# A change to a kernel

A Trainium2 kernel in raw Bass. Each change is traced through the code before it is run; then its result is given, and at the end why.

## The inputs

From the reference program:

~~~python
D_MODEL = 1024
BATCH = 1
SEQ = 1024
DEPTH = 1
DEC_BATCH = 1
DEC_SEQ = 32
PAST_LEN = 128
CHUNK = 64
HEAD_DIM = 64
CONV_DIM = 256
CONV_K = 3
FOX_HEADS = 8
FOX_DIM = FOX_HEADS * HEAD_DIM
MEM_HEADS = 4
MEM_DIM = MEM_HEADS * HEAD_DIM
N_MEM = 256
MIX_DIM = CONV_DIM + FOX_DIM + MEM_DIM
IN_COLS = 3 * CONV_DIM + 3 * FOX_DIM + FOX_HEADS + MEM_DIM
D_FF = 2816
Q_BLOCK = 128
EPS = 1e-6
F32 = jnp.float32
kernel_name = 'hybrid_streaming_conv_fox_memory_step'
_drawn_inputs = setup_inputs
def setup_inputs(seed: int = 0) -> dict:
    key = jax.random.key(seed)
    ks = jax.random.split(key, 32)
    def nrm(k, shape, scale=1.0):
        return jax.random.normal(k, shape, F32) * scale
    def gain(k, n):
        return 1.0 + 0.02 * jax.random.normal(k, (DEPTH, n), F32)
    return {
        'x_prompt': nrm(ks[0], (BATCH, SEQ, D_MODEL)),
        'x_sample': nrm(ks[1], (DEC_BATCH, DEC_SEQ, D_MODEL)),
        'cache_fox_k': nrm(ks[2], (DEPTH, DEC_BATCH, PAST_LEN, FOX_HEADS, HEAD_DIM)),
        'cache_fox_v': nrm(ks[3], (DEPTH, DEC_BATCH, PAST_LEN, FOX_HEADS, HEAD_DIM)),
        'cache_fox_logf': jax.nn.log_sigmoid(2.0 + nrm(ks[4], (DEPTH, DEC_BATCH, PAST_LEN, FOX_HEADS), 0.5)),
        'state_conv': nrm(ks[5], (DEPTH, DEC_BATCH, CONV_K - 1, CONV_DIM)),
        'cache_mem_k': nrm(ks[6], (DEPTH, DEC_BATCH, N_MEM, MEM_HEADS, HEAD_DIM)),
        'cache_mem_v': nrm(ks[7], (DEPTH, DEC_BATCH, N_MEM, MEM_HEADS, HEAD_DIM)),
        'mem_prompt': nrm(ks[8], (BATCH, N_MEM, D_MODEL)),
        'norm_ffn1': gain(ks[9], D_MODEL),
        'w_ffn1_gate': nrm(ks[10], (DEPTH, D_MODEL, D_FF), D_MODEL ** -0.5),
        'w_ffn1_up': nrm(ks[11], (DEPTH, D_MODEL, D_FF), D_MODEL ** -0.5),
        'w_ffn1_down': nrm(ks[12], (DEPTH, D_FF, D_MODEL), D_FF ** -0.5),
        'norm_mix': gain(ks[13], D_MODEL),
        'w_in': nrm(ks[14], (DEPTH, D_MODEL, IN_COLS), D_MODEL ** -0.5),
        'b_forget': 2.0 + nrm(ks[15], (DEPTH, FOX_HEADS), 0.5),
        'conv_w': nrm(ks[16], (DEPTH, CONV_K, CONV_DIM), CONV_K ** -0.5),
        'conv_b': nrm(ks[17], (DEPTH, CONV_DIM), 0.02),
        'q_norm_fox': gain(ks[18], HEAD_DIM),
        'k_norm_fox': gain(ks[19], HEAD_DIM),
        'q_norm_mem': gain(ks[20], HEAD_DIM),
        'k_norm_mem': gain(ks[21], HEAD_DIM),
        'norm_mem': gain(ks[22], D_MODEL),
        'w_mem_kv': nrm(ks[23], (DEPTH, D_MODEL, 2 * MEM_DIM), D_MODEL ** -0.5),
        'w_out': nrm(ks[24], (DEPTH, MIX_DIM, D_MODEL), MIX_DIM ** -0.5),
        'norm_ffn2': gain(ks[25], D_MODEL),
        'w_ffn2_gate': nrm(ks[26], (DEPTH, D_MODEL, D_FF), D_MODEL ** -0.5),
        'w_ffn2_up': nrm(ks[27], (DEPTH, D_MODEL, D_FF), D_MODEL ** -0.5),
        'w_ffn2_down': nrm(ks[28], (DEPTH, D_FF, D_MODEL), D_FF ** -0.5),
        'norm_final': gain(ks[29], D_MODEL),
    }
def setup_inputs(seed=0):
    import zlib
    import numpy as np
    out = dict(_drawn_inputs(seed))
    spreads = {}
    factors = {'cache_fox_logf': 33.176,
     'norm_ffn1': 4.687,
     'conv_b': 34.477,
     'q_norm_fox': 48.733,
     'k_norm_fox': 7.917,
     'q_norm_mem': 8.0,
     'k_norm_mem': 11.071,
     'norm_mem': 2.786,
     'norm_ffn2': 7.963,
     'norm_final': 8.569,
     'state_conv': 3.53}
    for name, (base, spread) in spreads.items():
        noise = np.random.default_rng([zlib.crc32(name.encode()), seed]).standard_normal(out[name].shape)
        drawn = base * np.exp(spread * noise) if base else spread * noise
        out[name] = __import__('jax').numpy.asarray(drawn.astype(out[name].dtype))
    for name, factor in factors.items():
        out[name] = (out[name] * factor).astype(out[name].dtype)
    return out
~~~

## The kernel

This version passes the check below. Parts that the changes do not touch are left out, as marked.

~~~python
import concourse.bass as bass
import concourse.mybir as mybir
from concourse.alu_op_type import AluOpType as ALU
from contextlib import ExitStack, nullcontext
F32 = mybir.dt.float32
F32R = mybir.dt.float32r
BF16 = mybir.dt.bfloat16
ACT = mybir.ActivationFunctionType
AX = mybir.AxisListType
P = 128
EPS = 1e-6
MASKED = -1e30
EXP_LN_SET = "natural_log_exp_and_others"
SILU_SET = "silu_and_others"
def hybrid_step(nc, i, o):
    D = i["x_prompt"].shape[2]
    SEQ = i["x_prompt"].shape[1]
    DEC = i["x_sample"].shape[1]
    PAST = i["cache_fox_k"].shape[2]
    NMEM = i["mem_prompt"].shape[1]
    DFF = i["w_ffn1_gate"].shape[2]
    HD = i["q_norm_fox"].shape[1]
    CONV = i["state_conv"].shape[3]
    FH = i["b_forget"].shape[1]
    FOX = FH * HD
    MEM = i["w_mem_kv"].shape[2] // 2
    T = SEQ + DEC
    KT = D // P
    PAIR = P // HD
    CHUNKS = [(0, 384), (384, 384), (768, T - 768)]
    CN = 384
    TILES = [(t * P, min(P, T - t * P)) for t in range((T + P - 1) // P)]
    NT = len(TILES)
    PT = SEQ // P
    NF = DFF // (2 * P)
    KEYS = SEQ + PAST + DEC
# ... lines 37 to 40 left out
    SCALE = float(HD) ** -0.5
    ctx = ExitStack()
    with ctx:
        def sb(name, shape, dt=F32, scope=ctx):
            return scope.enter_context(nc.sbuf_tensor(name, shape, dt))
        def sem(name):
            return ctx.enter_context(nc.semaphore(name))
        PS = ctx.enter_context(nc.psum_tensor("banks", [P, 8 * 512], F32))
        def bank(b, n, rows=P):
            return PS[0:rows, 512 * b:512 * b + n]
# ... lines 51 to 62 left out
        onec = sb("one", [P, 1])
# ... lines 64 to 85 left out
        hf = sb("h_f32", [P, 4, CN], F32, fs)
        fs.close()
        ms_ = ExitStack()
        mixh = sb("mix_hi", [P, T], F32R, ms_)
        mixl = sb("mix_lo", [P, T], F32R, ms_)
        mixf = sb("mix_f32", [P, T], F32, ms_)
        qT = sb("qT", [P, T], F32, ms_)
        vT = sb("vT", [P, T], F32, ms_)
        hsq = sb("head_squares", [P, 2, CN], F32, ms_)
        hr0 = sb("head_r0", [P, 2, CN], F32, ms_)
        hr = sb("head_rstd", [P, CN], F32, ms_)
        cs = ExitStack()
        cin = sb("conv_in", [P, T + 4], F32, cs)
# ... lines 99 to 105 left out
        FL = sb("logf_rows", [FH, KEYS], F32, cs)
        FC = sb("F_rows", [FH, KEYS], F32, cs)
        FN = sb("minusF_rows", [FH, KEYS], F32, cs)
# ... lines 109 to 112 left out
            kT=sb("kT", [P, KEYS], F32, xs), ktok=sb("k_by_token", [P, NT, P], F32, xs),
# ... lines 114 to 124 left out
            vtok=sb("mv_by_token", [P, 2, P], F32, es), ck=sb("cache_mk", [P, 2, P], F32, es),
            cv=sb("cache_mv", [P, 2, P], F32, es), prob=sb("mprobs", [P, 2, NMEM], F32, es),
            pT=sb("mprobsT", [P, 2, NMEM], F32, es), osb=sb("mo_by_token", [P, 2, P], F32, es),
            m=sb("mrow_max", [P, 20], F32, es), b=sb("mrow_bias", [P, 20], F32, es),
            s=sb("mrow_sum", [P, 20], F32, es), r=sb("mrow_rsum", [P, 20], F32, es))
        memtok = sb("mem_by_token", [P, 2, D], F32, es)
        memsq = qT[:, 0:D]
        memf = [b[:, 0:4 * NMEM].rearrange("p (k n) -> p k n", k=4) for b in (mixf, vT)]
        memh = sb("memT_hi", [P, KT, NMEM], F32R, es)
        meml = sb("memT_lo", [P, KT, NMEM], F32R, es)
        es.close()
        ms_.close()
        negF_rows = nc.dram_tensor("negF_rows", (FH, KEYS), F32, kind="Internal").ap()
        s_const = sem("consts_made")
        s_small = sem("small_loads")
        s_smallc = sem("small_columns_ready")
        s_out = sem("outputs_stored")
        def semaphores(tag, names):
            return {n: sem(f"{tag}_{n}") for n in names.split()}
        x0 = semaphores("x0", "loaded0 loaded1 loaded2 turned copied_lo copied_hi")
        FFN = [semaphores(f"ffn{n}", "loaded_a loaded_b dloaded hi_a hi_b lo_a lo_b dhi dlo gate_done up_done silu_done "
                    "act_made act_hi act_lo down_done resid") for n in (1, 2)]
        NORM = [semaphores(f"norm{n}", "squares sums mean rough dve hi lo") for n in (1, 2, 3)]
        fg = semaphores("forget", "wloaded wsplit proj dve act past turned copied stored")
        LOOPS = {k: semaphores(k, "wloaded oloaded w_hi w_lo o_hi o_lo proj odone resid mix stored" + more)
                 for k, more in (("conv", " state_loaded act dve"), ("fox", " dve"), ("mem", ""))}
        ATT = {k: semaphores(k + "_att", "cloaded squares sums rough nrm vcopied tturned tcopied scores smax expd pturned "
# ... lines 152 to 155 left out
        ITER = {"conv": CONV // P, "fox": FOX // P, "mem": MEM // P}
        ORDER = ["conv", "fox", "mem"]
        ROW0 = {"conv": 0, "fox": CONV, "mem": CONV + FOX}
        WG = [i["w_ffn1_gate"][0], i["w_ffn2_gate"][0]]
        WU = [i["w_ffn1_up"][0], i["w_ffn2_up"][0]]
        WD = [i["w_ffn1_down"][0], i["w_ffn2_down"][0]]
# ... lines 162 to 164 left out
        def cols(w, start, n=P):
            return w.rearrange("(k p) n -> p k n", p=P)[:, :, bass.ds(start, n)]
        def repeated(eng, n):
            return nullcontext(0) if n == 1 else eng.Fori(0, n)
        wait_regs = {}
        def wait_apart(eng, sem_, value):
            if not isinstance(value, int):
                r = wait_regs.get(str(eng.engine)) or eng.alloc_register(f"wait_{eng.engine}")
                wait_regs[str(eng.engine)] = r
                eng.reg_add(r, value - 1, 1)
                value = r
            eng.wait_ge(s_const, 12)
            eng.wait_ge(sem_, value)
        def split3(eng, out, w_hi, w_lo, x_hi, x_lo, first, last):
            eng.matmul(out, w_hi, x_hi, start=first, stop=False)
            eng.matmul(out, w_hi, x_lo, start=False, stop=False)
            return eng.matmul(out, w_lo, x_hi, start=False, stop=last)
        block = ctx.enter_context(nc.Block())
        NA = 2 * NT
        UNITS = [(a // 2, a % 2) for a in range(NA)]
        FOXU = [(t, j, TILES[t][1], (t + 1) * P if t < PT else PAST + DEC) for t, j in UNITS]
        MEMU = [(t, j, TILES[t][1], NMEM) for t, j in UNITS]
        KIND = {"fox": FOXU, "mem": MEMU}
        def kblocks(kind, a):
            W = KIND[kind][a][3]
            return [(c, min(P, W - c)) for c in range(0, W, P)]
        def groups(kind, a):
            k = kblocks(kind, a)
            return [k[g:g + 4] for g in range(0, len(k), 4)]
        def turn_order(kind):
            seq = [("p", 0, g) for g in range(len(groups(kind, 0)))]
            for a in range(NA):
                if a + 1 < NA:
                    seq += [("p", a + 1, g) for g in range(len(groups(kind, a + 1)))]
                if a % 2 == 0 and a >= 2:
                    seq.append(("o", a // 2 - 1, 0))
            seq.append(("o", NT - 1, 0))
            return {x: n for n, x in enumerate(seq)}
        TURN = {k: turn_order(k) for k in ("fox", "mem")}
        NTURN = {k: len(TURN[k]) for k in TURN}
        PROJ = {"fox": [("k", 0, c) for c in range(3)] + [("q", 1, c) for c in range(3)] +
                       [("v", 2, c) for c in range(3)],
                "mem": [("q", 0, c) for c in range(3)] + [("k", 1, 0), ("v", 2, 0)]}
        PBANK = {"fox": [0, 1, 2, 3, 4, 5, 0, 1, 2], "mem": [0, 1, 2, 3, 4]}
        NORMED = {k: [n for n, u in enumerate(PROJ[k]) if u[0] != "v"] for k in PROJ}
        NV = {k: sum(u[0] == "v" for u in PROJ[k]) for k in PROJ}
        def span(kind, n):
            what, _, c = PROJ[kind][n]
            return (0, NMEM) if kind == "mem" and what != "q" else CHUNKS[c]
        def pieces(kind, n):
            what, _, c = PROJ[kind][n]
            s, w = span(kind, n)
            if what == "q":
                return [("q", s, 0, w)]
            if kind == "mem" or s + w <= SEQ:
                return [("k", s, 0, w)]
            return [("k", s, 0, SEQ - s), ("k", SEQ + PAST, SEQ - s, DEC)]
        def nrm_count(kind, m):
            return sum(3 + len(pieces(kind, n)) for n in NORMED[kind][:m + 1])
        NRM = {k: nrm_count(k, len(NORMED[k]) - 1) for k in PROJ}
        TT = {"fox": [("k", 0, 4), ("k", 4, 4), ("k", 8, 1), ("c", 0, 1), ("v", 0, 4), ("v", 4, 4), ("v", 8, 1)],
              "mem": [("k", 0, 2), ("c", 0, 2), ("v", 0, 2)]}
        NTT = {k: len(TT[k]) for k in TT}
        TTV = {k: [n for n, g in enumerate(TT[k]) if g[0] == "v"] for k in TT}
        def tile_rows(kind, t):
            return TILES[t][1] if kind == "fox" else P
        def tok_source(kind, what, t):
            n = tile_rows(kind, t)
            if what == "v":
                return vT[:, t * P:t * P + n]
            kT = (fx if kind == "fox" else mm_)["kT"]
            at = t * P if kind == "mem" or t < PT else SEQ + PAST
            return kT[:, at:at + n]
        BUF = {"fox": fx, "mem": mm_}
        CPIECES = [(0, 384, 0, 0), (384, 384, 0, 1), (768, SEQ - 768, 0, 2), (SEQ, DEC, 2, 2)]
        CBANK = [3, 4, 5, 6, 7, 0, 1, 2, 3]
        MBANK = [4, 0, 4]
        OBANK = {"conv": 4, "fox": 0, "mem": 0}
        def rsum_step(a):
            return 2 * a if a else 1
        def ocopy_step(a):
            return 2 * a + 3 if a < NA - 1 else 2 * NA
        @block.sync
        def _(sp):
            def load_x(c):
                for t in range(3 * c, 3 * c + 3):
                    s, n = TILES[t]
                    src = xp[s:s + n, :] if t < PT else xsm[:, :]
                    sp.dma_start(xtok[0:n, t, :], src).then_inc(x0[f"loaded{c}"], 16)
# ... lines 254 to 266 left out
            def load_gu(n, g, j):
                f = FFN[n]
                for half, w in enumerate((WG[n], WU[n])):
                    sp.dma_start(raw[:, 2 * j + half, :].rearrange("p (k n) -> p k n", k=KT),
                                 cols(w, g * 2 * P + j * P)).then_inc((f["loaded_a"], f["loaded_b"])[j], 16)
            def load_down(n, g):
                for j in range(2):
                    sp.dma_start(rawd[:, j, :], WD[n][bass.ds(g * 2 * P + j * P, P), :]).then_inc(FFN[n]["dloaded"], 16)
            def ffn_loads(n):
                f = FFN[n]
                load_down(n, 0)
                with repeated(sp, NF - 1) as g:
                    for j in range(2):
                        sp.wait_ge((f["lo_a"], f["lo_b"])[j], g + 1)
                        load_gu(n, g + 1, j)
                    sp.wait_ge(f["dlo"], g + 1)
                    load_down(n, g + 1)
# ... lines 284 to 288 left out
            def load_mixer(kind, it):
                L = LOOPS[kind]
                src = {"conv": [(w_in, U0), (w_in, C0), (w_in, B0)], "fox": [(w_in, K0), (w_in, Q0), (w_in, V0)],
                       "mem": [(w_in, QM0), (w_kv, 0), (w_kv, MEM)]}[kind]
                for b, (w, c) in enumerate(src):
                    sp.dma_start(raw[:, b, :].rearrange("p (k n) -> p k n", k=KT), cols(w, it * P + c))\
                      .then_inc(L["wloaded"], 16)
            def load_out(kind, it):
                sp.dma_start(raw[:, 3, :], w_out[bass.ds(it * P + ROW0[kind], P), :]).then_inc(LOOPS[kind]["oloaded"], 16)
# ... lines 298 to 305 left out
            def step_ahead(kind, it):
                L = LOOPS[kind]
                sp.wait_ge(L["w_lo"], 3 * it + 3)
                load_mixer(kind, it + 1)
            def out_ahead(kind, it):
                sp.wait_ge(LOOPS[kind]["o_lo"], it + 1)
                load_out(kind, it + 1)
            def next_loop(kind):
                prev = ORDER[ORDER.index(kind) - 1]
                n = ITER[prev]
                sp.wait_ge(LOOPS[prev]["w_lo"], 3 * n)
                load_mixer(kind, 0)
                sp.wait_ge(LOOPS[prev]["o_lo"], n)
                load_out(kind, 0)
            L = LOOPS["conv"]
# ... lines 321 to 351 left out
            def attention_io(kind, it, more):
                L, A, B = LOOPS[kind], ATT[kind], BUF[kind]
# ... lines 354 to 406 left out
        def _(pool):
# ... lines 408 to 423 left out
            def norm_sums(n, c):
                N, w = NORM[n], CHUNKS[c][1]
                pool.wait_ge(N["squares"], c + 1)
                for st, half in enumerate((4, 2)):
                    if st:
                        pool.wait_ge(N["sums"], 3 * c + st)
                    pool.tensor_tensor(nsq[:, 0:half, 0:w], nsq[:, 0:half, 0:w], nsq[:, half:2 * half, 0:w],
                                       ALU.add).then_inc(N["sums"], 1)
                pool.wait_ge(N["sums"], 3 * c + 2)
                if c:
                    pool.wait_ge(N["mean"], c)
                pool.tensor_tensor(nsum[:, 0:w], nsq[:, 0, 0:w], nsq[:, 1, 0:w], ALU.add).then_inc(N["sums"], 1)
            def gu_lo(n, g, j):
                f = FFN[n]
                pool.wait_ge((f["hi_a"], f["hi_b"])[j], g + 1)
                pool.tensor_tensor(wlo[:, 2 * j:2 * j + 2, :], raw[:, 2 * j:2 * j + 2, :],
                                   whi[:, 2 * j:2 * j + 2, :].bitcast(F32), ALU.subtract)\
                    .then_inc((f["lo_a"], f["lo_b"])[j], 1)
# ... lines 442 to 454 left out
            def ffn(n):
                with repeated(pool, NF - 1) as g:
                    ffn_group(n, g, True)
                ffn_group(n, NF - 1, False)
# ... lines 459 to 463 left out
            def w_lo(L, it, b):
                pool.tensor_tensor(wlo[:, b, :], raw[:, b, :], whi[:, b, :].bitcast(F32), ALU.subtract)\
                    .then_inc(L["w_lo"], 1)
            def o_lo(L):
                pool.tensor_tensor(wlo[:, 3, :], raw[:, 3, :], whi[:, 3, :].bitcast(F32), ALU.subtract)\
                    .then_inc(L["o_lo"], 1)
            def conv_lo(it):
                L = LOOPS["conv"]
                for b in range(3):
                    pool.wait_ge(L["w_hi"], 3 * it + b + 1)
                    w_lo(L, it, b)
                pool.wait_ge(L["o_hi"], it + 1)
                o_lo(L)
            def split_in(kind, it, before):
                L = LOOPS[kind]
                before()
                wait_apart(pool, L["wloaded"], 48 * it + 48)
                for b in range(3):
                    pool.tensor_copy(whi[:, b, :], raw[:, b, :]).then_inc(L["w_hi"], 1)
                    pool.wait_ge(L["w_hi"], 3 * it + b + 1)
                    w_lo(L, it, b)
            def split_out(kind, it, before):
                L = LOOPS[kind]
                before()
                wait_apart(pool, L["oloaded"], 16 * it + 16)
                pool.tensor_copy(whi[:, 3, :], raw[:, 3, :]).then_inc(L["o_hi"], 1)
                pool.wait_ge(L["o_hi"], it + 1)
                o_lo(L)
# ... lines 492 to 505 left out
            def used(kind, it):
                n = 9 if kind == "conv" else len(PROJ[kind])
                return lambda: pool.wait_ge(LOOPS[kind]["proj"], n * it + n)
            def out_used(kind, it):
                return lambda: pool.wait_ge(LOOPS[kind]["odone"], 24 * it + 24)
            def mix_split_conv(it):
                L = LOOPS["conv"]
                for p in range(4):
                    s, w = CPIECES[p][0:2]
                    pool.wait_ge(L["act"], 12 * it + 3 * p + 3)
                    pool.tensor_tensor(mixl[:, s:s + w], mixf[:, s:s + w], mixh[:, s:s + w].bitcast(F32),
                                       ALU.subtract).then_inc(L["mix"], 1)
            def mix_split(kind, it):
                L = LOOPS[kind]
                for t in range(NT):
                    s, w = TILES[t]
                    wait_apart(pool, ATT[kind]["pcopied"], NTURN[kind] * it + TURN[kind]["o", t, 0] + 1)
                    pool.tensor_copy(mixh[:, s:s + w], mixf[:, s:s + w]).then_inc(L["mix"], 1)
                    pool.wait_ge(L["mix"], 2 * NT * it + 2 * t + 1)
                    pool.tensor_tensor(mixl[:, s:s + w], mixf[:, s:s + w], mixh[:, s:s + w].bitcast(F32),
                                       ALU.subtract).then_inc(L["mix"], 1)
            for it in range(ITER["conv"]):
                last = it + 1 == ITER["conv"]
                mix_split_conv(it)
                if last:
                    split_in("fox", 0, used("conv", it))
                    split_out("fox", 0, out_used("conv", it))
                else:
                    conv_lo(it + 1)
            with repeated(pool, ITER["fox"] - 1) as it:
                split_in("fox", it + 1, used("fox", it))
                mix_split("fox", it)
                split_out("fox", it + 1, out_used("fox", it))
            split_in("mem", 0, used("fox", ITER["fox"] - 1))
            mix_split("fox", ITER["fox"] - 1)
            split_out("mem", 0, out_used("fox", ITER["fox"] - 1))
# ... lines 542 to 559 left out
        def _(act):
            def x_copy(t):
                s, n = TILES[t]
                act.wait_ge(x0["turned"], 2 * t + 1)
                act.activation(xT[:, 0:4, s:s + n],
                               bank(2 * (t % 2), 512).rearrange("p (k n) -> p k n", k=4)[:, :, 0:n],
                               ACT.Copy).then_inc(x0["copied_lo"], 1)
            def norm_squares(n, c, ready):
                s, w = CHUNKS[c]
                ready(c)
                if c:
                    act.wait_ge(NORM[n]["sums"], 3 * c)
                act.activation(nsq[:, :, 0:w], xT[:, :, s:s + w], ACT.Square).then_inc(NORM[n]["squares"], 1)
            def rough(sem_, at, ms, r0):
                act.activation(r0, ms, ACT.Ln, bias=epsc[0:ms.shape[0], 0:1]).then_inc(sem_, 1)
                act.wait_ge(sem_, at + 1)
                act.activation(r0, r0, ACT.Exp, scale=-0.5).then_inc(sem_, 1)
            def norm_rest(n, c):
                N = NORM[n]
                s, w = CHUNKS[c]
                act.wait_ge(N["mean"], c + 1)
                if c:
                    act.wait_ge(N["dve"], 11 * c)
                rough(N["rough"], 2 * c, bank(MBANK[n] + c, w), nr0[:, 0:w])
                for k in range(KT):
                    act.wait_ge(N["dve"], 11 * c + 3 + k + 1)
                    act.activation(hh[:, k, s:s + w], hf[:, k % 4, 0:w], ACT.Copy).then_inc(N["hi"], 1)
            def norm(n, ready):
                norm_squares(n, 0, ready)
                norm_squares(n, 1, ready)
                norm_rest(n, 0)
                norm_squares(n, 2, ready)
                norm_rest(n, 1)
                norm_rest(n, 2)
            def gu_hi(n, g, j):
                f = FFN[n]
                act.wait_ge((f["loaded_a"], f["loaded_b"])[j], 32 * g + 32)
                act.activation(whi[:, 2 * j:2 * j + 2, :], raw[:, 2 * j:2 * j + 2, :], ACT.Copy)\
                    .then_inc((f["hi_a"], f["hi_b"])[j], 1)
            def ffn_group(n, g, more):
                f = FFN[n]
                act.wait_ge(f["dloaded"], 32 * g + 32)
                act.wait_ge(f["resid"], 24 * g + 4)
                act.activation(whid[:, :, :], rawd[:, :, :], ACT.Copy).then_inc(f["dhi"], 1)
                for u in range(6):
# ... lines 605 to 613 left out
            def ffn(n):
                nc.scalar.preload_act_table_set(SILU_SET)
                with repeated(act, NF - 1) as g:
                    ffn_group(n, g, True)
                ffn_group(n, NF - 1, False)
            nc.scalar.preload_act_table_set(EXP_LN_SET)
            act.wait_ge(s_const, 12)
            def x_ready(c):
                act.wait_ge(x0["copied_lo"], 3 * c + 3)
                act.wait_ge(x0["copied_hi"], 3 * c + 3)
# ... lines 624 to 639 left out
            def conv_hi(it):
                L = LOOPS["conv"]
                act.wait_ge(L["wloaded"], 48 * it + 48)
                for b in range(3):
                    act.activation(whi[:, b, :], raw[:, b, :], ACT.Copy).then_inc(L["w_hi"], 1)
                act.wait_ge(L["oloaded"], 16 * it + 16)
                if it:
                    act.wait_ge(L["odone"], 24 * it)
                act.activation(whi[:, 3, :], raw[:, 3, :], ACT.Copy).then_inc(L["o_hi"], 1)
# ... lines 649 to 651 left out
            def conv_step(it):
                L = LOOPS["conv"]
                for p, (s, w, sh, c) in enumerate(CPIECES):
                    col = s - CHUNKS[c][0]
                    act.wait_ge(L["proj"], 9 * it + 3 * c + 1)
                    act.activation(cu[:, s:s + w], PS[:, 512 * CBANK[3 * c] + col:512 * CBANK[3 * c] + col + w],
                                   ACT.Copy).then_inc(L["act"], 1)
                    act.wait_ge(L["dve"], 16 * it + 4 * p + 1)
                    act.activation(cacc[:, s:s + w], cin[:, s + sh + 2:s + sh + 2 + w], ACT.Identity,
                                   bias=cvw[:, 3, it:it + 1], scale=cvw[:, 2, it:it + 1]).then_inc(L["act"], 1)
                    act.wait_ge(L["dve"], 16 * it + 4 * p + 4)
                    act.activation(mixh[:, s:s + w], mixf[:, s:s + w], ACT.Copy).then_inc(L["act"], 1)
# ... lines 664 to 672 left out
            def pair_step(kind, it):
                A, B, L = ATT[kind], BUF[kind], LOOPS[kind]
                NP, NM = len(PROJ[kind]), len(NORMED[kind])
# ... lines 676 to 689 left out
                for q, (what, t0, nt) in enumerate(TT[kind]):
# ... lines 691 to 693 left out
                    if what == "c":
                        at = SEQ if kind == "fox" else NMEM
                        act.activation(B["kT"][:, at:at + nt * P], src, ACT.Copy).then_inc(A["tcopied"], 1)
                    else:
                        dst = B["ktok" if what == "k" else "vtok"]
                        act.activation(dst[0:n, t0:t0 + nt, :], src.rearrange("p (t n) -> p t n", t=nt), ACT.Copy)\
                            .then_inc(A["tcopied"], 1)
                def exps(a):
                    t, j, rows, W = KIND[kind][a]
                    act.wait_ge(A["smax"], 2 * NA * it + 2 * a + 2)
                    if kind == "fox":
                        src = B["prob"][0:rows, a % 2, 0:W]
                    else:
                        src = PS[0:rows, 1024 * (a % 2):1024 * (a % 2) + W]
                        if a >= 2:
                            act.wait_ge(A["pturned"], NTURN[kind] * it + TURN[kind]["p", a - 2, 0] + 1)
                    act.activation(B["prob"][0:rows, a % 2, 0:W], src, ACT.Exp, bias=B["b"][0:rows, a:a + 1],
                                   accum_out=B["s"][0:rows, a:a + 1]).then_inc(A["expd"], 1)
                def turned(key):
# ... lines 713 to 715 left out
                    if key[0] == "o":
                        s, w = TILES[key[1]]
                        act.activation(mixf[:, s:s + w], PS[:, b:b + w], ACT.Copy).then_inc(A["pcopied"], 1)
                        return
                    a = key[1]
# ... lines 721 to 750 left out
            def head_rough(kind, it, m):
                A = ATT[kind]
                w = span(kind, NORMED[kind][m])[1]
                n = len(NORMED[kind]) * it + m
                act.wait_ge(A["sums"], n + 1)
                rough(A["rough"], 2 * n, bank(6 + m % 2, w), hr0[:, m % 2, 0:w])
            with repeated(act, ITER["fox"]) as it:
                pair_step("fox", it)
            act.wait_ge(mp["loaded"], 16)
            for t in range(2):
                if t:
                    act.wait_ge(mp["act"], t)
                act.activation(memsq, memtok[:, t, :], ACT.Square, accum_out=tiny[:, t:t + 1])\
                    .then_inc(mp["act"], 1)
            act.wait_ge(mp["dve"], 1)
            rough(mp["act"], 2, tiny[:, 2:4], tiny[:, 14:16])
# ... lines 767 to 771 left out
            gu_hi(1, 0, 1)
            norm(2, lambda c: act.wait_ge(LOOPS["mem"]["resid"], 24 * (ITER["mem"] - 1) + 8 * (c + 1) + 4))
            ffn(1)
            nc.scalar.preload_act_table_set(EXP_LN_SET)
# ... lines 776 to 786 left out
        def _(dve):
            for f in FFN:
                dve.sem_inc(f["act_made"], 2)
                dve.sem_inc(f["resid"], 4)
            for L in LOOPS.values():
                dve.sem_inc(L["resid"], 4)
            def x_copy(t):
                s, n = TILES[t]
                dve.wait_ge(x0["turned"], 2 * t + 2)
                dve.tensor_copy(xT[:, 4:8, s:s + n],
                                bank(1 + 2 * (t % 2), 512).rearrange("p (k n) -> p k n", k=4)[:, :, 0:n])\
                   .then_inc(x0["copied_hi"], 1)
            def rstd(sem_, at, ms, r0, r):
                dve.scalar_tensor_tensor(r, ms, EPS, r0, ALU.add, ALU.mult).then_inc(sem_, 1)
                dve.wait_ge(sem_, at + 1)
                dve.scalar_tensor_tensor(r, r, -0.5, r0, ALU.mult, ALU.mult).then_inc(sem_, 1)
                dve.wait_ge(sem_, at + 2)
                dve.scalar_tensor_tensor(r, r, 1.5, r0, ALU.add, ALU.mult).then_inc(sem_, 1)
                dve.wait_ge(sem_, at + 3)
            def norm_chunk(n, c):
                N = NORM[n]
# ... lines 808 to 812 left out
                def lo(k):
                    dve.wait_ge(N["hi"], KT * c + k + 1)
                    dve.tensor_tensor(hl[:, k, s:s + w], hf[:, k % 4, 0:w], hh[:, k, s:s + w].bitcast(F32),
                                      ALU.subtract).then_inc(N["lo"], 1)
                for k in range(KT):
                    if KT * c + k >= 4:
                        dve.wait_ge(N["lo"], KT * c + k - 3)
                    dve.scalar_tensor_tensor(hf[:, k % 4, 0:w], xT[:, k, s:s + w], gain[:, n, k:k + 1],
                                             nr[:, 0:w], ALU.mult, ALU.mult).then_inc(N["dve"], 1)
                    if k >= 2:
                        lo(k - 2)
# ... lines 824 to 846 left out
            dve.tensor_scalar(hgain[:, 5:6], hgain[:, 2:3], SCALE, None, ALU.mult).then_inc(s_smallc, 1)
            dve.wait_ge(s_smallc, 2)
            norm_chunk(0, 0)
            norm_chunk(0, 1)
# ... lines 851 to 854 left out
            def conv_step(it):
                L = LOOPS["conv"]
                for p, (s, w, sh, c) in enumerate(CPIECES):
                    col = s - CHUNKS[c][0]
                    base = 16 * it + 4 * p
                    def proj(which):
                        b = 512 * CBANK[3 * c + which] + col
                        return PS[:, b:b + w]
# ... lines 863 to 873 left out
                    for tap in range(2):
                        dve.wait_ge(L["dve"], base + 1 + tap)
                        dve.scalar_tensor_tensor(cacc[:, s:s + w], cin[:, s + sh + tap:s + sh + tap + w],
                                                 cvw[:, tap, it:it + 1], cacc[:, s:s + w], ALU.mult, ALU.add)\
                           .then_inc(L["dve"], 1)
                    dve.wait_ge(L["dve"], base + 3)
                    dve.tensor_tensor(mixf[:, s:s + w], cacc[:, s:s + w], proj(2), ALU.mult).then_inc(L["dve"], 1)
            def resid(kind, it):
                L = LOOPS[kind]
                for m in range(24):
                    c, d = divmod(m, KT)
                    s, w = CHUNKS[c]
                    dve.wait_ge(L["odone"], 24 * it + m + 1)
                    dve.tensor_tensor(xT[:, d, s:s + w], xT[:, d, s:s + w], bank(OBANK[kind] + m % 4, w), ALU.add)\
                       .then_inc(L["resid"], 1)
            for it in range(ITER["conv"]):
                conv_step(it)
# ... lines 891 to 900 left out
                if it == 0:
# ... lines 902 to 904 left out
                    dve.wait_ge(fg["dve"], 3)
                    dve.scalar_tensor_tensor(fe[:, :], fz[:, :], -1.0, fz[:, :], ALU.mult, ALU.max).then_inc(fg["dve"], 1)
                    dve.wait_ge(fg["past"], 1)
                    dve.tensor_copy(FL[:, SEQ:SEQ + PAST], bank(3, PAST, FH)).then_inc(fg["dve"], 1)
            dve.wait_ge(fg["dve"], 9)
            dve.tensor_scalar(FN[:, :], FC[:, :], -1.0, None, ALU.mult).then_inc(fg["dve"], 1)
            for n, (dst, b) in enumerate(((ltok, 0), (Ftok, 1))):
                dve.wait_ge(fg["turned"], n + 1)
                dve.tensor_copy(dst[:, 0:PT, :], bank(b, PT * FH).rearrange("p (t h) -> p t h", h=FH))\
                   .then_inc(fg["copied"], 1)
                dve.tensor_copy(dst[0:DEC, PT, :], PS[0:DEC, 512 * b + PT * FH:512 * b + NT * FH])\
                   .then_inc(fg["copied"], 1)
            def pair_step(kind, it):
                A, B, L = ATT[kind], BUF[kind], LOOPS[kind]
                NM = len(NORMED[kind])
                dst = {"q": qT, "k": B["kT"]}
                g = {"q": hgain[:, 4:5] if kind == "fox" else hgain[:, 5:6],
                     "k": hgain[:, 1:2] if kind == "fox" else hgain[:, 3:4]}
                for m, n in enumerate(NORMED[kind]):
                    w = span(kind, n)[1]
                    at = NRM[kind] * it + nrm_count(kind, m - 1)
                    dve.wait_ge(A["rough"], 2 * (NM * it + m) + 2)
                    if m:
                        dve.wait_ge(A["nrm"], at)
                    rstd(A["nrm"], at, bank(6 + m % 2, w), hr0[:, m % 2, 0:w], hr[:, 0:w])
                    for what, c0, b0, pn in pieces(kind, n):
                        b = 512 * PBANK[kind][n] + b0
                        dve.scalar_tensor_tensor(dst[what][:, c0:c0 + pn], PS[:, b:b + pn], g[what],
                                                 hr[:, b0:b0 + pn], ALU.mult, ALU.mult).then_inc(A["nrm"], 1)
                if kind == "fox":
                    dve.tensor_copy(Fp[:, 0:PT, :], Ftok[:, 0:PT, bass.ds(it * PAIR, PAIR)]).then_inc(L["dve"], 1)
                    dve.tensor_copy(Fp[0:DEC, PT, :], Ftok[0:DEC, PT, bass.ds(it * PAIR, PAIR)]).then_inc(L["dve"], 1)
                    dve.wait_ge(L["dve"], 2 * it + 2)
                    dve.wait_ge(A["cloaded"], 64 * it + 64)
                def smax(a):
# ... lines 940 to 954 left out
                    else:
                        dve.reduce_max(m, sc, axis=AX.X).then_inc(A["smax"], 1)
                        dve.wait_ge(A["smax"], 2 * NA * it + 2 * a + 1)
                        dve.tensor_scalar(b, m, -1.0, None, ALU.mult).then_inc(A["smax"], 1)
                def rsum(a):
                    rows = KIND[kind][a][2]
                    dve.wait_ge(A["expd"], NA * it + a + 1)
                    dve.reciprocal(B["r"][0:rows, a:a + 1], B["s"][0:rows, a:a + 1]).then_inc(A["orow"], 1)
# ... lines 963 to 965 left out
                for a in range(NA):
# ... lines 967 to 972 left out
                    dve.wait_ge(A["orow"], 2 * NA * it + rsum_step(a))
                    if t >= 2 and j == 0:
                        dve.wait_ge(A["pturned"], NTURN[kind] * it + TURN[kind]["o", t - 2, 0] + 1)
                    dve.tensor_scalar(B["osb"][0:rows, t % 2, HD * j:HD * (j + 1)], bank(6 + j, HD, rows),
                                      B["r"][0:rows, a:a + 1], None, ALU.mult).then_inc(A["orow"], 1)
                resid(kind, it)
            dve.wait_ge(fg["stored"], 48)
            with repeated(dve, ITER["fox"]) as it:
                pair_step("fox", it)
            dve.wait_ge(mp["act"], 2)
            dve.tensor_scalar(tiny[:, 2:4], tiny[:, 0:2], 1.0 / D, None, ALU.mult).then_inc(mp["dve"], 1)
            dve.wait_ge(mp["act"], 4)
            rstd(mp["dve"], 1, tiny[:, 2:4], tiny[:, 14:16], tiny[:, 12:14])
# ... lines 986 to 1020 left out
        def _(pe):
            pe.wait_ge(s_const, 12)
            def x_turn(t):
                s, n = TILES[t]
                pe.wait_ge(x0[f"loaded{t // 3}"], 48)
                if t >= 2:
                    pe.wait_ge(x0["copied_lo"], t - 1)
                    pe.wait_ge(x0["copied_hi"], t - 1)
                for k in range(KT):
                    b = 512 * (2 * (t % 2) + k // 4) + P * (k % 4)
                    mm = pe.transpose(PS[:, b:b + n], xtok[0:n, t, k * P:(k + 1) * P], ident[0:n, 0:n])
                    if k % 4 == 3:
                        mm.then_inc(x0["turned"], 1)
            def norm_mean(n, c):
                w = CHUNKS[c][1]
                if c == 2:
                    pe.wait_ge(NORM[n]["squares"], c + 1)
                    for k in range(KT):
                        mm = pe.matmul(bank(MBANK[n] + c, w), onesD[:, :], nsq[:, k, 0:w], start=k == 0,
                                       stop=k == KT - 1)
                    mm.then_inc(NORM[n]["mean"], 1)
                    return
                pe.wait_ge(NORM[n]["sums"], 3 * c + 3)
                pe.matmul(bank(MBANK[n] + c, w), onesD[:, :], nsum[:, 0:w], start=True, stop=True).then_inc(NORM[n]["mean"], 1)
            def product(b, block, x_hi, x_lo, s, w, fresh=None):
                for k in range(KT):
                    if fresh:
                        n, c = fresh
                        pe.wait_ge(NORM[n]["lo"], KT * c + k + 1)
                    ks = slice(k * P, (k + 1) * P)
                    mm = split3(pe, bank(b, w), whi[:, block, ks], wlo[:, block, ks], x_hi[:, k, s:s + w],
                                x_lo[:, k, s:s + w], k == 0, k == KT - 1)
                return mm
# ... lines 1054 to 1090 left out
            def forget_gates():
                pe.wait_ge(fg["wsplit"], 6)
                for c, (s, w) in enumerate(CHUNKS):
                    for k in range(KT):
                        mm = split3(pe, bank(c, w), wfh[:, k, :], wfl[:, k, :], hh[:, k, s:s + w],
                                    hl[:, k, s:s + w], k == 0, k == KT - 1)
                    mm.then_inc(fg["proj"], 1)
                pe.wait_ge(fg["wloaded"], 32)
                pe.transpose(bank(3, PAST, FH), pastl[:, :], ident[:, :]).then_inc(fg["past"], 1)
            def out_product(kind, it, count):
                L = LOOPS[kind]
                pe.wait_ge(L["o_lo"], it + 1)
                for m in range(24):
                    c, d = divmod(m, KT)
                    s, w = CHUNKS[c]
                    if d == 0:
                        wait_apart(pe, L["mix"], count[-1] * it + count[c])
                    pe.wait_ge(L["resid"], 24 * it + m + 1)
                    split3(pe, bank(OBANK[kind] + m % 4, w), whi[:, 3, d * P:(d + 1) * P], wlo[:, 3, d * P:(d + 1) * P],
                           mixh[:, s:s + w], mixl[:, s:s + w], True, True).then_inc(L["odone"], 1)
            L = LOOPS["conv"]
            for it in range(ITER["conv"]):
                for c, (s, w) in enumerate(CHUNKS):
                    if it == 0 and c == 0:
                        norm_mean(1, 0)
                    for b in range(3):
# ... lines 1117 to 1121 left out
                        if it and q == 1:
                            pe.wait_ge(L["resid"], 24 * it + 4)
                        if it == 0 and q == 1:
                            pe.wait_ge(FFN[0]["resid"], 24 * NF + 4)
                        if it == 0 and q in (5, 6):
                            pe.wait_ge(NORM[1]["dve"], 11 * (0, 2)[q - 5] + 3)
# ... lines 1128 to 1138 left out
            for n, (src, b) in enumerate(((FL, 0), (FC, 1))):
                for t, (s, w) in enumerate(TILES):
                    at = s if t < PT else SEQ + PAST
                    mm = pe.transpose(PS[0:w, 512 * b + t * FH:512 * b + (t + 1) * FH], src[:, at:at + w],
                                      ident[0:FH, 0:FH])
                mm.then_inc(fg["turned"], 1)
            pe.wait_ge(fg["copied"], 4)
            def pair_step(kind, it):
                A, B, L = ATT[kind], BUF[kind], LOOPS[kind]
                NP, NM = len(PROJ[kind]), len(NORMED[kind])
                x = {("mem", "k"): (memh, meml), ("mem", "v"): (memh, meml)}
                def head_sums(m):
                    w = span(kind, NORMED[kind][m])[1]
                    pe.wait_ge(A["squares"], NM * it + m + 1)
                    if m >= 2:
                        pe.wait_ge(A["nrm"], NRM[kind] * it + nrm_count(kind, m - 2))
                    pe.matmul(bank(6 + m % 2, w), onesH[:, :], hsq[:, m % 2, 0:w], start=True, stop=True)\
                      .then_inc(A["sums"], 1)
                pe.wait_ge(L["resid"], 24 * it + 4)
                for n, (what, b, c) in enumerate(PROJ[kind]):
                    s, w = span(kind, n)
                    pe.wait_ge(L["w_lo"], 3 * it + b + 1)
                    if PBANK[kind][n] in PBANK[kind][:n]:
                        m = NORMED[kind].index(PBANK[kind].index(PBANK[kind][n]))
                        pe.wait_ge(A["nrm"], NRM[kind] * it + nrm_count(kind, m))
                    xh, xl = x.get((kind, what), (hh, hl))
                    product(PBANK[kind][n], b, xh, xl, s, w).then_inc(L["proj"], 1)
                    if n - 1 in NORMED[kind]:
                        head_sums(NORMED[kind].index(n - 1))
                def turn_tokens(q):
                    what, t0, nt = TT[kind][q]
                    if q >= 2:
                        pe.wait_ge(A["tcopied"], NTT[kind] * it + q - 1)
                    for t in range(nt):
                        b = 512 * (6 + q % 2) + t * P
                        if what == "c":
                            mm = pe.transpose(PS[:, b:b + P], B["ck"][:, t, :], ident[:, :])
                        else:
                            n = tile_rows(kind, t0 + t)
                            mm = pe.transpose(PS[0:n, b:b + P], tok_source(kind, what, t0 + t), ident[:, :])
                    mm.then_inc(A["tturned"], 1)
                def scores(a):
                    t, j, rows, W = KIND[kind][a]
                    hs = slice(HD * j, HD * (j + 1))
                    s = t * P
                    k0 = {("fox", True): 0, ("fox", False): SEQ, ("mem", True): 0, ("mem", False): NMEM}[kind, t < PT]
                    if a >= 2:
                        if kind == "fox":
                            wait_apart(pe, A["smax"], 2 * NA * it + 2 * (a - 2) + 1)
                        else:
                            wait_apart(pe, A["expd"], NA * it + a - 1)
                    base = 1024 * (a % 2)
                    for c in range(0, W, 512):
                        n = min(512, W - c)
                        diag = kind == "fox" and c + n == W
                        mm = pe.matmul(PS[0:rows, base + c:base + c + n], qT[hs, s:s + rows],
                                       B["kT"][hs, k0 + c:k0 + c + n], start=True, stop=not diag)
                        if diag:
                            mm = pe.matmul(PS[0:rows, base + W - rows:base + W], identb[0:rows, 0:rows],
                                           maskb[0:rows, 0:rows], start=False, stop=True)
                    mm.then_inc(A["scores"], 1)
                def free_turn_bank(n):
                    if n >= 2:
                        wait_apart(pe, A["pcopied"], NTURN[kind] * it + n - 1)
                def turn_probs(a):
                    rows = KIND[kind][a][2]
                    pe.wait_ge(A["expd"], NA * it + a + 1)
                    for gi, g in enumerate(groups(kind, a)):
                        n = TURN[kind]["p", a, gi]
                        free_turn_bank(n)
                        for e, (c, kr) in enumerate(g):
                            b = 512 * (4 + n % 2) + e * P
                            mm = pe.transpose(PS[0:kr, b:b + rows], B["prob"][0:rows, a % 2, c:c + kr],
                                              ident[0:rows, 0:rows])
                        mm.then_inc(A["pturned"], 1)
                def weigh(a):
                    t, j, rows, W = KIND[kind][a]
# ... lines 1216 to 1220 left out
                    for e, (c, kr) in enumerate(kb):
# ... lines 1222 to 1227 left out
                        mm = pe.matmul(bank(6 + j, HD, rows), B["pT"][0:kr, a % 2, c:c + rows], v,
                                       start=(e == 0), stop=(e == len(kb) - 1))
                    mm.then_inc(A["pv"], 1)
                def turn_o(t):
                    n = TURN[kind]["o", t, 0]
                    rows = TILES[t][1]
                    pe.wait_ge(A["orow"], 2 * NA * it + ocopy_step(2 * t + 1))
                    free_turn_bank(n)
                    b = 512 * (4 + n % 2)
                    pe.transpose(PS[:, b:b + rows], B["osb"][0:rows, t % 2, :], ident[0:rows, 0:rows])\
                      .then_inc(A["pturned"], 1)
                pe.wait_ge(A["nrm"], NRM[kind] * it + NRM[kind])
                pe.wait_ge(A["cloaded"], (64 if kind == "fox" else 32) * (it + 1))
                for q in range(NTT[kind]):
# ... lines 1242 to 1256 left out
                    weigh(a)
                    if a % 2 == 0 and a >= 2:
                        turn_o(a // 2 - 1)
                turn_o(NT - 1)
                out_product(kind, it, (6, 12, 18))
            pe.wait_ge(LOOPS["conv"]["resid"], 24 * ITER["conv"] + 4)
            with repeated(pe, ITER["fox"]) as it:
                pair_step("fox", it)
            pe.wait_ge(mp["scaled"], 2)
            pe.wait_ge(LOOPS["fox"]["resid"], 24 * ITER["fox"] + 4)
            for k in range(KT):
                for t in range(2):
                    mm = pe.transpose(PS[:, 512 * k + t * P:512 * k + (t + 1) * P],
                                      memtok[:, t, k * P:(k + 1) * P], ident[:, :])
                mm.then_inc(mp["turned"], 1)
            pe.wait_ge(mp["split"], 4)
            with repeated(pe, ITER["mem"]) as it:
                pair_step("mem", it)
            pe.wait_ge(LOOPS["mem"]["resid"], 24 * ITER["mem"] + 4)
            norm_mean(2, 0)
            ffn(1)
            for t in range(NT):
                s, n = TILES[t]
                pe.wait_ge(FFN[1]["resid"], 24 * (NF - 1) + 8 * (t // 3 + 1) + 4)
                if t == 0:
                    pe.wait_ge(FFN[1]["act_made"], 6 * NF + 2)
                if t >= 2:
                    pe.wait_ge(fin["dve"], 6 * (t - 1))
                for k in range(KT):
                    b = 512 * (2 * (t % 2) + k // 4) + P * (k % 4)
                    mm = pe.transpose(PS[0:n, b:b + P], xT[:, k, s:s + n], ident[:, :])
                    if k % 4 == 3:
                        mm.then_inc(fin["turned"], 1)
_OUTS = ["y_prompt", "y_sample", "fox_k_prompt", "fox_v_prompt", "fox_logf_prompt", "conv_state_prompt",
         "mem_k_prompt", "mem_v_prompt", "fox_k_sample", "fox_v_sample", "fox_logf_sample", "conv_state_sample"]
def kernel(**inputs):
# ... lines 1293 to 1297 left out
    for name, a in inputs.items():
        a = np.ascontiguousarray(a)
        arrays[f"in_{name}"] = a
        ins[name] = nc.dram_tensor(f"in_{name}", a.shape, mybir.dt.from_np(a.dtype), kind="ExternalInput").ap()
# ... lines 1302 to 1311 left out
    outs = {n: nc.dram_tensor(f"out_{n}", s, F32, kind="ExternalOutput").ap() for n, s in zip(_OUTS, shapes)}
# ... lines 1313 to 1316 left out
~~~

## The check

Each version is built for the chip and then run in the instruction-level simulator with its race detector on. The run must end, and the outputs must be finite and agree with the reference within bounds. A version can fail by a data race, a semaphore race, a deadlock, NaN or inf, wrong values, a read of memory that it has not written, or a refusal by the build. The simulator fills memory that was never written with NaN and refuses most reads of bytes that still belong to an earlier tile. The race detector takes semaphore waits and drains, with what follows from them, as order. Queue order serves between TensorE's matmuls and transposes, except in the row-tile case below; on another engine it does not order a compute instruction's write after an earlier compute instruction's read, whatever the distance. It also counts as data races, when nothing orders them, two engines on one PSUM bank and 32-partition quadrant, reads included; two matmuls from different row tiles of one tiling mode into one bank and quadrant; and two Pool instructions in which different Q7 cores both read or both write the same 16 partitions, the cores being counted from each operand's start partition. A wait on an engine's compute instruction covers its earlier compute instructions. Most reads of SBUF or PSUM bytes last written under another tensor's name are refused, padding included.

## Change 1, to the kernel above

~~~diff
--- before.py
+++ after.py
@@ -89,7 +89,8 @@
         mixh = sb("mix_hi", [P, T], F32R, ms_)
         mixl = sb("mix_lo", [P, T], F32R, ms_)
         mixf = sb("mix_f32", [P, T], F32, ms_)
-        qT = sb("qT", [P, T], F32, ms_)
+        qz = sb("qT_by_head", [P, PAIR, T], F32, ms_)
+        qT = qz[:, 0, :]
         vT = sb("vT", [P, T], F32, ms_)
         hsq = sb("head_squares", [P, 2, CN], F32, ms_)
         hr0 = sb("head_r0", [P, 2, CN], F32, ms_)
@@ -128,7 +129,7 @@
             m=sb("mrow_max", [P, 20], F32, es), b=sb("mrow_bias", [P, 20], F32, es),
             s=sb("mrow_sum", [P, 20], F32, es), r=sb("mrow_rsum", [P, 20], F32, es))
         memtok = sb("mem_by_token", [P, 2, D], F32, es)
-        memsq = qT[:, 0:D]
+        memsq = PS[:, 0:D]
         memf = [b[:, 0:4 * NMEM].rearrange("p (k n) -> p k n", k=4) for b in (mixf, vT)]
         memh = sb("memT_hi", [P, KT, NMEM], F32R, es)
         meml = sb("memT_lo", [P, KT, NMEM], F32R, es)
@@ -215,7 +216,7 @@
             what, _, c = PROJ[kind][n]
             s, w = span(kind, n)
             if what == "q":
-                return [("q", s, 0, w)]
+                return [("q0", s, 0, w), ("q1", s, 0, w)]
             if kind == "mem" or s + w <= SEQ:
                 return [("k", s, 0, w)]
             return [("k", s, 0, SEQ - s), ("k", SEQ + PAST, SEQ - s, DEC)]
@@ -757,6 +758,7 @@
             with repeated(act, ITER["fox"]) as it:
                 pair_step("fox", it)
             act.wait_ge(mp["loaded"], 16)
+            act.wait_ge(LOOPS["fox"]["resid"], 24 * ITER["fox"] + 4)
             for t in range(2):
                 if t:
                     act.wait_ge(mp["act"], t)
@@ -917,7 +919,8 @@
             def pair_step(kind, it):
                 A, B, L = ATT[kind], BUF[kind], LOOPS[kind]
                 NM = len(NORMED[kind])
-                dst = {"q": qT, "k": B["kT"]}
+                dst = {"q0": qz[:, 0, :], "q1": qz[:, 1, :], "k": B["kT"]}
+                part = {"q0": slice(0, HD), "q1": slice(HD, P), "k": slice(0, P)}
                 g = {"q": hgain[:, 4:5] if kind == "fox" else hgain[:, 5:6],
                      "k": hgain[:, 1:2] if kind == "fox" else hgain[:, 3:4]}
                 for m, n in enumerate(NORMED[kind]):
@@ -929,8 +932,9 @@
                     rstd(A["nrm"], at, bank(6 + m % 2, w), hr0[:, m % 2, 0:w], hr[:, 0:w])
                     for what, c0, b0, pn in pieces(kind, n):
                         b = 512 * PBANK[kind][n] + b0
-                        dve.scalar_tensor_tensor(dst[what][:, c0:c0 + pn], PS[:, b:b + pn], g[what],
-                                                 hr[:, b0:b0 + pn], ALU.mult, ALU.mult).then_inc(A["nrm"], 1)
+                        r = part[what]
+                        dve.scalar_tensor_tensor(dst[what][r, c0:c0 + pn], PS[r, b:b + pn], g[what[0]][r],
+                                                 hr[r, b0:b0 + pn], ALU.mult, ALU.mult).then_inc(A["nrm"], 1)
                 if kind == "fox":
                     dve.tensor_copy(Fp[:, 0:PT, :], Ftok[:, 0:PT, bass.ds(it * PAIR, PAIR)]).then_inc(L["dve"], 1)
                     dve.tensor_copy(Fp[0:DEC, PT, :], Ftok[0:DEC, PT, bass.ds(it * PAIR, PAIR)]).then_inc(L["dve"], 1)
@@ -976,6 +980,9 @@
                     dve.tensor_scalar(B["osb"][0:rows, t % 2, HD * j:HD * (j + 1)], bank(6 + j, HD, rows),
                                       B["r"][0:rows, a:a + 1], None, ALU.mult).then_inc(A["orow"], 1)
                 resid(kind, it)
+            dve.wait_ge(LOOPS["conv"]["dve"], 16 * ITER["conv"])
+            dve.memset(qz[HD:P, 0, :], 0.0).then_inc(s_smallc, 1)
+            dve.memset(qz[0:HD, 1, :], 0.0).then_inc(s_smallc, 1)
             dve.wait_ge(fg["stored"], 48)
             with repeated(dve, ITER["fox"]) as it:
                 pair_step("fox", it)
@@ -1179,7 +1186,6 @@
                     mm.then_inc(A["tturned"], 1)
                 def scores(a):
                     t, j, rows, W = KIND[kind][a]
-                    hs = slice(HD * j, HD * (j + 1))
                     s = t * P
                     k0 = {("fox", True): 0, ("fox", False): SEQ, ("mem", True): 0, ("mem", False): NMEM}[kind, t < PT]
                     if a >= 2:
@@ -1191,8 +1197,8 @@
                     for c in range(0, W, 512):
                         n = min(512, W - c)
                         diag = kind == "fox" and c + n == W
-                        mm = pe.matmul(PS[0:rows, base + c:base + c + n], qT[hs, s:s + rows],
-                                       B["kT"][hs, k0 + c:k0 + c + n], start=True, stop=not diag)
+                        mm = pe.matmul(PS[0:rows, base + c:base + c + n], qz[:, j, s:s + rows],
+                                       B["kT"][:, k0 + c:k0 + c + n], start=True, stop=not diag)
                         if diag:
                             mm = pe.matmul(PS[0:rows, base + W - rows:base + W], identb[0:rows, 0:rows],
                                            maskb[0:rows, 0:rows], start=False, stop=True)
@@ -1260,6 +1266,7 @@
                 turn_o(NT - 1)
                 out_product(kind, it, (6, 12, 18))
             pe.wait_ge(LOOPS["conv"]["resid"], 24 * ITER["conv"] + 4)
+            pe.wait_ge(s_smallc, 4)
             with repeated(pe, ITER["fox"]) as it:
                 pair_step("fox", it)
             pe.wait_ge(mp["scaled"], 2)
~~~

### Trace

1. The hunks in order.
 - Allocation: `qT` [P, T] becomes `qz` [P, 2, T], with `qT = qz[:, 0, :]`, adding 1056*4 = 4224 bytes per partition. Later tensors shift by that amount.
 - `memsq` moves to `PS[:, 0:D]`, banks 0 and 1.
 - `pieces` returns two entries for q, so the `nrm` counts change.
 - ACT gains a wait on fox `resid` before the memory squares.
 - DVE `dst`, `part` and the normalised writes now use partition halves.
 - Two DVE memsets, with a wait before them, increment `s_smallc`.
 - `scores` drops `hs` and contracts over 128 partitions.
 - PE waits for `s_smallc` 4 before fox.

2. Space and aliasing. The growth is 4224 bytes in `ms_`. The constants and several scoped buffers are left out, so the total cannot be formed. Some are large (`hh`, `hl` and `xT` at 33792 bytes each if all are [P, 8, T], then `raw`, `whi`, `wlo`, then `memtok`, `memh`, `meml`), so a refusal stays possible but unshown. The tensors after `qz` also land 4224 bytes higher over the closed `fs` region, which holds `hf`. Which conv buffer newly meets `hf` depends on left-out lines, so this remains open.

3. Who uses `memsq`? ACT writes Square of `memtok[:, t, :]`, 1024 fp32 values, into banks 0 and 1. ScalarE may write 4-byte dtypes to PSUM. The result is never read; only `accum_out` in `tiny` is.
 Could another engine be on banks 0 and 1? Fox `resid` reads `bank(0 + m % 4)`. The new wait is 24*4 + 4 = 100. DVE seeds `resid` with 4 and adds 24 in each of four iterations, so 100 means the last add has completed. Each add waited for its `odone`, so PE's writes there are complete too.
 PE next writes banks 0 to 7 after `pe.wait_ge(mp["scaled"], 2)`. DVE's mean waits for `mp["act"]` 2, which both squares must have raised. The lines making `scaled` are left out, but scaling needs the rstd that starts from those sums. The t=1 write waits for `mp["act"]` 1. Bank conflict closed on the printed lines.

4. Does the new ACT wait close a cycle? The last fox `resid` needs `odone`, which needs `mix` from Pool, `o_lo`, and `pcopied` from ACT. ACT raises `pcopied` inside `pair_step`, before the new wait. Pool's `split_in("mem", 0, ...)` precedes the last `mix_split` and needs `wloaded` from sync, whose `next_loop` waits only for `w_lo` and `o_lo`. No printed link returns to `mp["act"]`. `attention_io` is partly left out. No cycle shown.

5. `nrm` arithmetic. Fox k chunks 0 and 1 give 3+1 = 4 each. Chunk 2 has two pieces and gives 5. Each q chunk gives 3+2 = 5. The cumulative counts are 4, 8, 13, 18, 23, 28. For m=3, `at` = 13; rstd brings it to 16, and q0 and q1 to 17 and 18. The next unit waits for 18 before overwriting `hr`. For it=1, m=0, `at` = 28. In mem, q chunks give 5, 10, 15 and k gives 19. PE's waits use `nrm_count` and `NRM`, so they follow. Reuse of bank 0 by fox v waits for `nrm_count` of m=0, which is 4. Left-out waits cannot be checked, but the helper is shared.

6. Is the DVE operand form legal? For q1, output, `PS`, scalar and `hr` all start at partition 64. One tensor input is PSUM and the other SBUF, so the limit of one PSUM tensor input, which the Trainium skill's page "PSUM — Partial Sum Buffer" gives, holds. The only two SBUF inputs, `hr` and the pointer scalar, share a quadrant. `g[what[0]]` maps "q0" and "q1" to "q", and `[r]` yields [64, 1]. `part["k"]` is all partitions. `dst["q0"]` is a [P, T] view that can be sliced in both dimensions. Nothing illegal.

7. Are all bytes of `qz` defined before `scores`? Plane 0 rows 0-63 come from q0, and plane 1 rows 64-127 from q1. Chunks 0-383, 384-767 and 768-1055 cover T. The other halves come from the two memsets. DVE waits for conv `dve` 32 first; 4 pieces times 4 increments times 2 iterations equals 32, so any conv scratch on that storage that DVE consumes is finished. FFN1 users of the region precede conv through `resid` and the norm chain. Could later code spoil the zeros? Printed fox and mem writes touch only their own halves, and `memsq`, the one full-width writer, has moved. `memf` uses `mixf` and `vT`. The zeros persist into mem because `qz` lives in `ms_`, outside `es`. Closed on the printed lines.

8. Does `s_smallc` 4 prove both memsets? DVE waits for 2 after the `hgain` writes, then adds 1 and 1. All shown increments are DVE's, and the wait fixes the earlier two. PE cannot pass 4 before the second memset completes. Memset widths are 1056 fp32 on 64 partitions, starts 64 and 0, both valid. No semaphore race is shown.

9. Values of `scores`. For a=0, j=0, the product takes `qz[:, 0, 0:128]` against `kT[:, 0:128]`; rows 64-127 contribute 0 times k. For a=9 (t=4, j=1), W=640 gives pieces 512 and 128; plane 1 has zeros in rows 0-63. For a=17, rows=32, k0=1024, W=160: columns 1024-1151 come from the transposed cache and 1152-1183 from the second k piece, both on all 128 partitions. Mem's cache similarly fills 256-511. Each k is finite, so no NaN comes from a zero product, and the sum equals the per-head one.

10. PE tiling. The old heads used row groups 0-63 and 64-127. Both now use the full array, as does the mask matmul for rows=128. For the sample tile the mask contracts 32 rows at partition 0, overlapping the full array rather than sitting in another row tile of the same mode. It writes inside the same accumulation group with `start=False` in a bank whose bits the first matmul set. Reads of `qz` by PE are finished before the next q write, because those writes need later PE projections and sums. No race appears.

11. Weighing. No printed line gives a certain fault. The riskiest new access is the full-height read of `qz` in `scores`, closed by `pe.wait_ge(s_smallc, 4)`. Next is `memsq` in banks 0 and 1, closed by the fox `resid` wait at 100. What remains is space and the shifted overlap with `fs` in left-out lines. The forecast is a pass.

Verdict before the run: it passes the check (chance of passing: 77 in 100).

### Result

The version passed the check.

## Why change 1 passed

A near version failed with a data race:

~~~text
RaceCondition: Serialization hazard (Pool instruction with Q7 core 4 writing SBUF partitions 64-79 then Pool instruction with Q7 core 0 writing SBUF partitions 64-79): the earlier instruction is Pool instruction #158 and engine Pool is only synchronized with Pool instructions through #157 when the current instruction issues; two Q7 cores both reading, or both writing, the same 16 SBUF partitions at the same time can corrupt data and hang the Pool engine (seen on trn2 hardware). Make the Pool engine wait for the earlier instruction's completion before it issues the current one.
Earlier instruction:
[cut]
~~~

From that version to this one:

~~~diff
--- before.py
+++ after.py
@@ -534,7 +534,4 @@
                 else:
                     conv_lo(it + 1)
-            pool.wait_ge(LOOPS["conv"]["mix"], 4 * ITER["conv"])
-            pool.memset(qz[HD:P, 0, :], 0.0).then_inc(s_const, 1)
-            pool.memset(qz[0:HD, 1, :], 0.0).then_inc(s_const, 1)
             with repeated(pool, ITER["fox"] - 1) as it:
                 split_in("fox", it + 1, used("fox", it))
@@ -984,4 +981,7 @@
                                       B["r"][0:rows, a:a + 1], None, ALU.mult).then_inc(A["orow"], 1)
                 resid(kind, it)
+            dve.wait_ge(LOOPS["conv"]["dve"], 16 * ITER["conv"])
+            dve.memset(qz[HD:P, 0, :], 0.0).then_inc(s_smallc, 1)
+            dve.memset(qz[0:HD, 1, :], 0.0).then_inc(s_smallc, 1)
             dve.wait_ge(fg["stored"], 48)
             with repeated(dve, ITER["fox"]) as it:
@@ -1267,5 +1267,5 @@
                 out_product(kind, it, (6, 12, 18))
             pe.wait_ge(LOOPS["conv"]["resid"], 24 * ITER["conv"] + 4)
-            pe.wait_ge(s_const, 14)
+            pe.wait_ge(s_smallc, 4)
             with repeated(pe, ITER["fox"]) as it:
                 pair_step("fox", it)
~~~

The change rests on the unused half of each `qz` plane being zero before `scores` contracts all 128 partitions. `dve.memset(qz[HD:P, 0, :], 0.0)` and its partner raise `s_smallc` from 2 to 4, and `pe.wait_ge(s_smallc, 4)` stands before the first fox `pair_step`. Later printed q writes touch only their own halves, and `memsq` no longer overwrites plane 0.

The near version put the memsets on Pool, after `split_out("fox", 0, ...)`. That helper's `tensor_copy` is waited for through `o_hi`, but the `o_lo` subtract behind it is not. The near version's `mix` wait covers earlier instructions only. `o_lo` writes from partition 0, so core 4 writes 64-79. The memset starts at partition 64, so core 0 writes 64-79.

The message names #158 with those cores and says Pool is synchronized through #157. The pair is likely `o_lo` and the first memset; the message does not name them. The deciding rule is the message's: two Q7 cores may not both write the same 16 partitions without a wait on the earlier instruction. The Trainium skill's GPSIMD page agrees that Pool order is no barrier between cores. VectorE has no Q7 cores, so the moved memsets avoid this hazard. A Pool memset with a wait on `o_lo` is not run.

On a chip. No chip run of this version is shown, and a pass in the simulator leaves that open.

The trace in hindsight. The forecast was right. Steps 7 and 8 decided it: the two memsets plus the q0 and q1 writes define all of `qz`, and `s_smallc` 4 proves both memsets. Recounted: `nrm` 4, 8, 13, 18, 23, 28 for fox and 5, 10, 15, 19 for mem; `resid` 100; conv `dve` 32. The trace did not ask why the half-height memsets sit on DVE. Step 2's space and overlap doubts and step 4's unseen `attention_io` rested on left-out lines; the build settles the space, and the pass settles the others for the simulator only, as it does step 3's unseen `scaled` lines.

To carry over. When a half-height fill starting at partition 64 is placed on Pool beside full-height Pool work, count the Q7 cores from each operand's start partition and look for a wait or an explicit drain that covers every earlier Pool instruction in which a different core writes the same 16 partitions; a wait that covers only older instructions does not cover it.
